# A change to a kernel

A Trainium2 kernel in Tile. Each change is traced through the code before it is run; then its result is given, and at the end why.

## The inputs

From the reference program:

~~~python
D_MODEL = 1024
BATCH = 1
SEQ = 256
DEPTH = 2
GRID_W = 64
CTX_LEN = 256
HEAD_DIM = 64
ATTN_WIDTH = D_MODEL // 2
N_Q_HEADS = ATTN_WIDTH // HEAD_DIM
N_KV_HEADS = 2
Q_GROUP = N_Q_HEADS // N_KV_HEADS
KV_WIDTH = N_KV_HEADS * HEAD_DIM
ATTN_SCALE = HEAD_DIM ** -0.5
Q_BLOCK = 128
ROPE_THETA = 10000.0
POOL_WINDOWS = (2, 4, 8, 16)
POOL_WIDTH = D_MODEL - ATTN_WIDTH
POOL_GROUP_DIM = POOL_WIDTH // len(POOL_WINDOWS)
IN_A_WIDTH = ATTN_WIDTH + 2 * KV_WIDTH + POOL_WIDTH
OUT_A_WIDTH = ATTN_WIDTH + POOL_WIDTH
CHUNK = 128
GMLP_WIDTH = D_MODEL
GMLP_GROUPS = 8
GMLP_GROUP_DIM = GMLP_WIDTH // GMLP_GROUPS
D_FF = 2816
N_MOD = 9
EPS = 1e-6
N_EVEN = (DEPTH + 1) // 2
N_ODD = DEPTH // 2
kernel_name = "hybrid_attn_pool_gmlp_dit_trunk"
_drawn_inputs = setup_inputs
def setup_inputs(seed: int = 0) -> dict:
    key = jax.random.key(seed)
    ks = jax.random.split(key, 20)
    f32 = jnp.float32
    def nrm(k, shape, fan_in):
        return jax.random.normal(k, shape, f32) * (fan_in ** -0.5)
    def gain(k, shape):
        return 1.0 + 0.05 * jax.random.normal(k, shape, f32)
    return {
        "x": jax.random.normal(ks[0], (BATCH, SEQ, D_MODEL), f32),
        "c": jax.random.normal(ks[1], (BATCH, D_MODEL), f32),
        "ctx": jax.random.normal(ks[2], (BATCH, CTX_LEN, D_MODEL), f32),
        "c_ctx": jax.random.normal(ks[3], (D_MODEL,), f32),
        "w_mod": 0.5 * nrm(ks[4], (DEPTH, D_MODEL, N_MOD * D_MODEL), D_MODEL),
        "b_mod": 0.01 * jax.random.normal(ks[5], (DEPTH, N_MOD * D_MODEL), f32),
        "norm_g": gain(ks[6], (DEPTH, 3, D_MODEL)),
        "ffn_w13": nrm(ks[7], (DEPTH, 2, D_MODEL, 2 * D_FF), D_MODEL),
        "ffn_w2": nrm(ks[8], (DEPTH, 2, D_FF, D_MODEL), D_FF),
        "w_in_a": nrm(ks[9], (N_EVEN, D_MODEL, IN_A_WIDTH), D_MODEL),
        "qk_norm_g": gain(ks[10], (N_EVEN, 2, HEAD_DIM)),
        "pool_w": nrm(ks[11], (N_EVEN, len(POOL_WINDOWS), POOL_GROUP_DIM, POOL_GROUP_DIM), POOL_GROUP_DIM),
        "pool_scale": gain(ks[12], (N_EVEN, POOL_WIDTH)),
        "w_out_a": nrm(ks[13], (N_EVEN, OUT_A_WIDTH, D_MODEL), OUT_A_WIDTH),
        "w_in_c": nrm(ks[14], (N_ODD, D_MODEL, 2 * GMLP_WIDTH), D_MODEL),
        "v_norm_g": gain(ks[15], (N_ODD, GMLP_WIDTH)),
        "w_sp": nrm(ks[16], (N_ODD, GMLP_GROUPS, CHUNK, CHUNK), CHUNK),
        "b_sp": gain(ks[17], (N_ODD, GMLP_GROUPS, CHUNK)),
        "w_out_c": nrm(ks[18], (N_ODD, GMLP_WIDTH, D_MODEL), GMLP_WIDTH),
    }
def setup_inputs(seed=0):
    import zlib
    import numpy as np
    out = dict(_drawn_inputs(seed))
    spreads = {}
    factors = {'ctx': 5.028,
     'b_mod': 3.738,
     'qk_norm_g': 8.0,
     'pool_scale': 5.628,
     'v_norm_g': 5.251,
     'b_sp': 5.528}
    for name, (base, spread) in spreads.items():
        noise = np.random.default_rng([zlib.crc32(name.encode()), seed]).standard_normal(out[name].shape)
        drawn = base * np.exp(spread * noise) if base else spread * noise
        out[name] = __import__('jax').numpy.asarray(drawn.astype(out[name].dtype))
    for name, factor in factors.items():
        out[name] = (out[name] * factor).astype(out[name].dtype)
    return out
~~~

## The kernel

This version passes the check below.

~~~python
from contextlib import ExitStack
import numpy as np
import concourse.bass as bass
import concourse.tile as tile
from concourse import mybir
from concourse._compat import with_exitstack
F32 = mybir.dt.float32
F32R = mybir.dt.float32r
BF16 = mybir.dt.bfloat16
AF = mybir.ActivationFunctionType
ALU = mybir.AluOpType
AX = mybir.AxisListType
P = 128
D = 1024
NK = D // P
T = 256
FF = 2816
NF = FF // P
NH = NF // 2
EPS = 1e-6
NMOD = 72
NR = 3
WINDOWS = (2, 4, 8, 16)
ATTN_SCALE = 0.125
C_BMOD, C_NG, C_VG, C_PS, C_QK, C_END = 0, 144, 192, 200, 204, 206
K_BLK, K_ROT, K_COS, K_SIN, K_HSEL, K_END = 0, 128, 256, 512, 768, 770
@with_exitstack
def trunk(ctx: ExitStack, tc: tile.TileContext, I, out):
    nc = tc.nc
    V, S, PE = nc.vector, nc.scalar, nc.tensor
    const = ctx.enter_context(tc.tile_pool(name="const", bufs=1))
    wpool = ctx.enter_context(tc.tile_pool(name="wpool", bufs=1))
    tmp = ctx.enter_context(tc.tile_pool(name="tmp", bufs=1))
    pp = ctx.enter_context(tc.tile_pool(name="pp", bufs=8, space=bass.MemoryType.PSUM))
    def bank():
        return pp.tile([P, 512], F32, name="ps")
    X = const.tile([P, NK, 2 * T], F32, name="X")
    cc = const.tile([P, 2, D], F32, name="cc")
    par = const.tile([P, C_END], F32, name="par")
    ident = const.tile([P, P], F32, name="ident")
    ones = const.tile([P, P], F32, name="ones")
    AH = const.tile([P, NK, 516], F32R, name="AH")
    AL = const.tile([P, NK, 516], F32R, name="AL")
    rb = const.tile([P, 2 * T], F32, name="rb")
    acc = const.tile([P, 2 * T], F32, name="acc")
    mod = const.tile([P, 3, NMOD], F32, name="mod")
    gs = const.tile([P, 3, 3, NK], F32, name="gs")
    gate = const.tile([P, 3, 3, NK], F32, name="gate")
    epsb = const.tile([P, 1], F32, name="epsb")
    V.memset(epsb, EPS)
    V.memset(ones, 1.0)
    MOD_ORDER = [[j * NK + k for k in range(NK) for j in (0, 1)] + list(range(16, NMOD)),
                 list(range(NMOD))]
    def load_mod(layer, i, eng):
        w = wpool.tile([P, D], F32, name="wm", bufs=4)
        eng.dma_start(out=w, in_=I["w_mod"][layer, i])
        return w
    def use_mod(layer, i, w, pin=lambda ins: ins):
        ch = MOD_ORDER[layer][i]
        n = 2 if layer == 0 and ch < 40 else 1
        for st in range(n):
            res = w if st == n - 1 else tmp.tile([P, D], BF16, name="junk", bufs=1)
            pin(V.tensor_tensor_reduce(out=res, in0=w, in1=cc[:, st, :], scale=1.0,
                                       scalar=0.0, op0=ALU.mult, op1=ALU.add,
                                       accum_out=mod[:, 2 * layer + st, ch:ch + 1]))
    def finish_mod(layer, j, n=1, ks=slice(0, NK)):
        st = slice(2, 3) if layer else slice(0, 2 if j < 5 else 1)
        ns, nk = st.stop - st.start, ks.stop - ks.start
        m = mod.rearrange("p s (j k) -> p s j k", k=NK)[:, st, j:j + n, ks]
        b = par[:, C_BMOD + layer * NMOD:C_BMOD + (layer + 1) * NMOD]
        b = b.rearrange("p (j k) -> p j k", k=NK)[:, j:j + n, ks].unsqueeze(1)
        V.tensor_tensor(out=m, in0=m, in1=b.broadcast_to([P, ns, n, nk]), op=ALU.add)
        sub, kind = (j + n - 1) // 3, (j + n - 1) % 3
        last = m[:, :, n - 1]
        if kind == 1:
            g0 = C_NG + (layer * 3 + sub) * NK
            g = par[:, g0 + ks.start:g0 + ks.stop].unsqueeze(1).broadcast_to([P, ns, nk])
            V.scalar_tensor_tensor(out=gs[:, st, sub, ks], in0=last, scalar=1.0, in1=g,
                                   op0=ALU.add, op1=ALU.mult)
        if kind == 2:
            V.tensor_scalar(gate[:, st, sub, ks], last, 1.0 if j == 5 else 0.5, None, ALU.mult)
    mod_jobs = [(0, i) for i in range(16, NMOD)] + [(1, i) for i in range(NMOD)]
    room = [0.0]
    def run_mods(share):
        room[0] += share
        while mod_jobs:
            layer, i = mod_jobs[0]
            cost = 2 if layer == 0 and i < 40 else 1
            if room[0] < cost:
                return
            room[0] -= cost
            mod_jobs.pop(0)
            use_mod(layer, i, load_mod(layer, i, nc.gpsimd), tc.keep_in_program_order)
            if i % 8 == 7:
                finish_mod(layer, i // 8)
    def need_mods(layer, j):
        while mod_jobs and mod_jobs[0] <= (layer, 8 * j + 7):
            run_mods(1)
    def load_w(src, n, pin=lambda ins: ins):
        raw = wpool.tile([P, 2048], F32, name="raw", bufs=2)
        hi = wpool.tile([P, 2048], F32R, name="whi", bufs=3)
        lo = wpool.tile([P, 2048], F32R, name="wlo", bufs=3)
        nc.sync.dma_start(out=raw[:, :n], in_=src)
        for c in (slice(0, n // 2), slice(n // 2, n)):
            split(hi[:, c], lo[:, c], raw[:, c], pin)
        return hi, lo
    def in_tiles(hi, lo, mhs, offs, w, late=False):
        ps = [bank() for _ in mhs for _ in offs]
        for ks in ((range(NK - 1), range(NK - 1, NK)) if late else (range(NK),)):
            for i, mh in enumerate(mhs):
                cs = slice(mh * P, mh * P + P)
                for j, o in enumerate(offs):
                    for k in ks:
                        mm3(ps[i * len(offs) + j][:, :w], hi[:, k, cs], lo[:, k, cs],
                            AH[:, k, o:o + w], AL[:, k, o:o + w], k == 0, k == NK - 1)
        return ps
    def mm3(ps, wh, wl, xh, xl, first, last):
        PE.matmul(ps, wl, xh, start=first, stop=False)
        PE.matmul(ps, wh, xh, start=False, stop=False)
        PE.matmul(ps, wh, xl, start=False, stop=last)
    def split(hi, lo, src, pin=lambda ins: ins):
        S.copy(hi, src)
        pin(V.tensor_tensor(out=lo, in0=src, in1=hi.bitcast(F32), op=ALU.subtract))
    def square_acc(k, n):
        sq = tmp.tile([P, 2 * T], F32, name="sq", bufs=2)
        if k == 0:
            S.activation(out=acc[:, :n], in_=X[:, k, :n], func=AF.Square)
        else:
            S.activation(out=sq[:, :n], in_=X[:, k, :n], func=AF.Square)
            V.tensor_tensor(out=acc[:, :n], in0=acc[:, :n], in1=sq[:, :n], op=ALU.add)
    owed = []
    def rstd():
        if owed:
            n = owed.pop()
            ps = bank()
            PE.matmul(ps[:, :n], ones, acc[:, :n], start=True, stop=True)
            S.activation(out=rb[:, :n], in_=ps[:, :n], func=AF.Sqrt, scale=1.0 / D, bias=epsb)
            V.reciprocal(rb[:, :n], rb[:, :n])
    def prep_shift(off, sh):
        s2 = sh.unsqueeze(2).broadcast_to([P, NK, 2])
        V.tensor_copy(AH[:, :, off + T:off + T + 2], s2)
        V.tensor_tensor(out=AL[:, :, off + T:off + T + 2], in0=s2,
                        in1=AH[:, :, off + T:off + T + 2].bitcast(F32), op=ALU.subtract)
    def prep_raw(k, off, xs, g):
        S.activation(out=AH[:, k, off:off + T], in_=xs, func=AF.Identity, scale=g)
        V.scalar_tensor_tensor(out=AL[:, k, off:off + T], in0=xs, scalar=g,
                               in1=AH[:, k, off:off + T].bitcast(F32),
                               op0=ALU.mult, op1=ALU.subtract)
    def prep_full(k, off, xs, r, g, sh):
        h = tmp.tile([P, T], F32, name="hn", bufs=2)
        V.tensor_tensor(out=h, in0=xs, in1=r, op=ALU.mult)
        S.activation(out=h, in_=h, func=AF.Identity, scale=g, bias=sh)
        split(AH[:, k, off:off + T], AL[:, k, off:off + T], h)
    def glu(ps, defer, n, hi, lo):
        sa = tmp.tile([P, 2 * T], F32, name="sa", bufs=2)
        h32 = tmp.tile([P, 2 * T], F32, name="h32", bufs=2)
        if defer:
            cb = tmp.tile([P, 2], F32, name="cb", bufs=4)
            zb = tmp.tile([P, T], F32, name="hn", bufs=2)
            V.tensor_copy(cb[:, 0:1], ps[0][:, T:T + 1])
            V.tensor_copy(cb[:, 1:2], ps[1][:, T:T + 1])
            V.tensor_tensor(out=sa[:, :T], in0=ps[0][:, :T], in1=rb[:, :T], op=ALU.mult)
            S.activation(out=sa[:, :T], in_=sa[:, :T], func=AF.Silu, bias=cb[:, 0:1])
            V.tensor_tensor(out=zb, in0=ps[1][:, :T], in1=rb[:, :T], op=ALU.mult)
            V.scalar_tensor_tensor(out=h32[:, :T], in0=zb, scalar=cb[:, 1:2],
                                   in1=sa[:, :T], op0=ALU.add, op1=ALU.mult)
        else:
            S.activation(out=sa[:, :n], in_=ps[0][:, :n], func=AF.Silu)
            V.tensor_tensor(out=h32[:, :n], in0=ps[1][:, :n], in1=sa[:, :n], op=ALU.mult)
        split(hi, lo, h32[:, :n])
    def ffn(fi, layer, sub, n, mods, after, started=()):
        defer = n == T
        with tc.tile_pool(name=f"ffn{fi}", bufs=1) as fp:
            HH = fp.tile([P, NH, 2 * T], F32R, name="HH")
            HL = fp.tile([P, NH, 2 * T], F32R, name="HL")
            for half in range(2):
                hc = half * T if n == T else 0
                for fl in range(NH):
                    f = half * NH + fl
                    if f < len(started):
                        ps = started[f]
                    else:
                        hi, lo = load_w(I["w13"][fi, f], 2048)
                        hi = hi.rearrange("p (k c) -> p k c", k=NK)
                        lo = lo.rearrange("p (k c) -> p k c", k=NK)
                        ps = in_tiles(hi, lo, (0, 1), (0,), T + 2 if defer else n, late=f == 0)
                    rstd()
                    glu(ps, defer, n, HH[:, fl, hc:hc + n], HL[:, fl, hc:hc + n])
                    if f >= len(started) and (n > T or 3 <= f):
                        run_mods(mods[0])
                need_mods(layer, 3 * sub + 2)
                for m in range(NK):
                    hi, lo = load_w(I["w2"][fi, half, m], NH * P)
                    ps = bank()
                    for k in range(NH):
                        cs = slice(k * P, k * P + P)
                        mm3(ps[:, :n], hi[:, cs], lo[:, cs], HH[:, k, hc:hc + n],
                            HL[:, k, hc:hc + n], k == 0, k == NH - 1)
                    if half == 1 and n == T and m == 0:
                        after(None)
                    V.scalar_tensor_tensor(out=X[:, m, :T], in0=ps[:, :T],
                                           scalar=gate[:, 2 * layer, sub, m:m + 1], in1=X[:, m, :T],
                                           op0=ALU.mult, op1=ALU.add)
                    if n == 2 * T:
                        V.scalar_tensor_tensor(out=X[:, m, T:], in0=ps[:, T:n],
                                               scalar=gate[:, 1, sub, m:m + 1], in1=X[:, m, T:],
                                               op0=ALU.mult, op1=ALU.add)
                        if half == 1 and m == 0:
                            after(None)
                    if half == 1:
                        after(m)
                    if n > T or half == 0 or m < 4:
                        run_mods(mods[1])
    def next_norm(layer, sub, n):
        def after(m):
            need_mods(layer, 3 * sub + 1)
            sh0 = 3 * sub * NK
            if m is None:
                prep_shift(0, mod[:, 2 * layer, sh0:sh0 + NK])
                if n == 2 * T:
                    prep_shift(T + 2, mod[:, 1, sh0:sh0 + NK])
                return
            prep_raw(m, 0, X[:, m, :T], gs[:, 2 * layer, sub, m:m + 1])
            if n == 2 * T:
                prep_raw(m, T + 2, X[:, m, T:], gs[:, 1, sub, m:m + 1])
            square_acc(m, n)
            if m == NK - 1:
                owed.append(n)
        return after
    def out_proj(src, srcs, layer, after, loaded=()):
        for mp in range(4):
            hi, lo = loaded[mp] if mp < len(loaded) else load_w(src[mp], 2048)
            hi = hi.rearrange("p (k c) -> p k c", k=NK)
            lo = lo.rearrange("p (k c) -> p k c", k=NK)
            for mh in range(2):
                m = 2 * mp + mh
                cs = slice(mh * P, mh * P + P)
                ps = bank()
                for k in range(NK):
                    mm3(ps[:, :T], hi[:, k, cs], lo[:, k, cs], srcs[k][0], srcs[k][1],
                        k == 0, k == NK - 1)
                if m == 0:
                    after(None)
                V.scalar_tensor_tensor(out=X[:, m, :T], in0=ps[:, :T],
                                       scalar=gate[:, 2 * layer, 1, m:m + 1], in1=X[:, m, :T],
                                       op0=ALU.mult, op1=ALU.add)
                after(m)
    def mixer_a(after):
        with tc.tile_pool(name="mixa", bufs=1) as mp:
            poolw = mp.tile([P, 4, P], F32, name="poolw")
            cst = mp.tile([P, K_END], F32, name="cst")
            nc.sync.dma_start(out=cst, in_=I["cst"])
            rot = cst[:, K_ROT:K_ROT + P]
            cosT = cst[:, K_COS:K_COS + T]
            sinT = cst[:, K_SIN:K_SIN + T]
            hsel = cst[:, K_HSEL:K_HSEL + 2]
            nc.sync.dma_start(out=poolw, in_=I["pool_w"])
            OH = AH[:, :, T + 2:2 * T + 2]
            OL = AL[:, :, T + 2:2 * T + 2]
            QH, QL = (wpool.tile([P, 4, T], F32R, name="wm", bufs=4) for _ in range(2))
            KH, KL = (wpool.tile([P, 2, T], F32R, name="wm", bufs=4) for _ in range(2))
            VV = mp.tile([P, 4, P], F32, name="VV")
            kz, vz, ksq = (X[:, 2 * i:2 * i + 2, T:] for i in range(3))
            qs = mp.tile([P, 4, 2, 2], F32, name="qs")
            wcur = {}
            def weights(pair):
                if pair not in wcur:
                    hi, lo = load_w(I["w_in_a"][pair], 2048)
                    wcur[pair] = (hi.rearrange("p (k c) -> p k c", k=NK),
                                  lo.rearrange("p (k c) -> p k c", k=NK))
                return wcur[pair]
            def proj(pair, mh, dst, ps=None, part=0):
                if ps is None:
                    ps = in_tiles(*weights(pair), (mh,), (0,), T + 2)[0]
                c = mp.tile([P, 1], F32, name="col", bufs=8)
                V.tensor_copy(c, ps[:, T:T + 1])
                V.tensor_tensor(out=dst, in0=ps[:, :T], in1=rb[:, part * T:part * T + T],
                                op=ALU.mult)
                return c
            def rotate(z, n):
                zs = tmp.tile([P, 2 * T], F32, name="h32", bufs=2)[:, :n * T]
                zs3 = zs.rearrange("p (a t) -> p a t", a=n)
                V.tensor_tensor(out=zs3, in0=z, in1=sinT.unsqueeze(1).broadcast_to([P, n, T]),
                                op=ALU.mult)
                V.tensor_tensor(out=z, in0=z, in1=cosT.unsqueeze(1).broadcast_to([P, n, T]),
                                op=ALU.mult)
                ps = bank()[:, :n * T]
                PE.matmul(ps, rot, zs, start=True, stop=True)
                V.tensor_tensor(out=z, in0=ps.rearrange("p (a t) -> p a t", a=n), in1=z, op=ALU.add)
            def kv(mh, part, ps):
                z = (kz, vz)[mh][:, part]
                c = proj(0, mh, z, ps, part)
                S.activation(out=z, in_=z, func=AF.Identity, bias=c)
                if mh == 0:
                    S.activation(out=ksq[:, part], in_=z, func=AF.Square)
            def k_norm():
                ps = bank()
                for i in range(4):
                    PE.matmul(ps[:, 2 * i:2 * i + 2], ksq[:, i // 2, i % 2 * P:i % 2 * P + P], hsel,
                              start=True, stop=True)
                rk = mp.tile([P, 8], F32, name="rk")
                S.activation(out=rk, in_=ps[:, 0:8], func=AF.Sqrt, scale=1.0 / 64, bias=epsb)
                V.reciprocal(rk, rk)
                return rk
            def k_scale(rk):
                ps = spread([rk[:, 2 * i:2 * i + 2] for i in range(4)])
                V.scalar_tensor_tensor(out=kz, in0=kz, scalar=par[:, C_QK + 1:C_QK + 2],
                                       in1=ps.rearrange("p (a t) -> p a t", a=2),
                                       op0=ALU.mult, op1=ALU.mult)
            def spread(cols):
                ps = bank()
                for i, c in enumerate(cols):
                    for g in range(2):
                        PE.matmul(ps[64 * g:64 * g + 64, i * P:i * P + P],
                                  c[:, g:g + 1].broadcast_to([P, 64]), ident, start=True, stop=True)
                return ps
            def k_rope():
                rotate(kz[:, 0:1], 1)
                split(KH, KL, kz)
            def v_turn():
                ps = bank()
                for i in range(4):
                    PE.transpose(ps[:, i * P:i * P + P],
                                 vz[:, i // 2, i % 2 * P:i % 2 * P + P], ident)
                S.copy(VV, ps.rearrange("p (i c) -> p i c", i=4))
            qz, qsq = {}, {}
            def q_proj(t):
                if t % 2 == 0:
                    qz[t // 2] = mp.tile([P, 2, T], F32, name="qz", bufs=2)
                z = qz[t // 2][:, t % 2]
                sq = mp.tile([P, T], F32, name="qsq", bufs=4)
                c = proj(1 + t // 2, t % 2, z)
                S.activation(out=sq, in_=z, func=AF.Square, bias=c)
                g = par[:, C_QK:C_QK + 1]
                cg = mp.tile([P, 1], F32, name="col", bufs=8)
                V.tensor_tensor(out=cg, in0=c, in1=g, op=ALU.mult)
                S.activation(out=z, in_=z, func=AF.Identity, scale=g, bias=cg)
                qsq[t] = sq
            def q_sums(t):
                sq = qsq.pop(t)
                for b in range(2):
                    c = 4 * t + 2 * b
                    PE.matmul(qps[:, c:c + 2], sq[:, b * P:b * P + P], hsel, start=True, stop=True)
            def q_rope(h):
                z = qz.pop(h)
                rotate(z, 2)
                split(QH[:, 2 * h:2 * h + 2], QL[:, 2 * h:2 * h + 2], z)
            def q_norm():
                q16 = qs.rearrange("p t b h -> p (t b h)")
                S.activation(out=q16, in_=qps[:, 0:16], func=AF.Sqrt, scale=1.0 / 64, bias=epsb)
                V.reciprocal(q16, q16)
                V.tensor_scalar(q16, q16, ATTN_SCALE, None, ALU.mult)
            pds = {}
            def p_proj(gi):
                w = WINDOWS[gi]
                icnt = mp.tile([P, T], F32, name="icnt", bufs=2)
                nc.sync.dma_start(out=icnt, in_=I["icnt"][gi].partition_broadcast(P))
                pb = mp.tile([P, T + 16], F32, name="pb", bufs=2)
                nc.gpsimd.memset(pb[:, 0:8], 0.0)
                nc.gpsimd.memset(pb[:, 8 + T:], 0.0)
                mid = pb[:, 8:8 + T]
                c = proj(0, 0, mid, pps.pop(gi))
                S.activation(out=mid, in_=mid, func=AF.Identity, bias=c)
                cur, width, step = pb, T + 16, 1
                while step < w:
                    nxt = mp.tile([P, T + 16], F32, name="pw", bufs=2)
                    V.tensor_tensor(out=nxt[:, :width - step], in0=cur[:, :width - step],
                                    in1=cur[:, step:width], op=ALU.add)
                    cur, width, step = nxt, width - step, 2 * step
                st = 8 - w // 2
                pd = mp.tile([P, T], F32, name="pd", bufs=2)
                V.tensor_tensor(out=pd, in0=cur[:, st:st + T], in1=icnt, op=ALU.mult)
                V.tensor_tensor(out=pd, in0=pd, in1=mid, op=ALU.subtract)
                pds[gi] = pd
            def p_finish(gi):
                ps = bank()
                PE.matmul(ps[:, :T], poolw[:, gi], pds.pop(gi), start=True, stop=True)
                g = par[:, C_PS + gi:C_PS + gi + 1]
                S.activation(out=OH[:, gi], in_=ps[:, :T], func=AF.Identity, scale=g)
                V.scalar_tensor_tensor(out=OL[:, gi], in0=ps[:, :T], scalar=g,
                                       in1=OH[:, gi].bitcast(F32), op0=ALU.mult, op1=ALU.subtract)
            pes, pts = {}, {}
            su = mp.tile([P, 4, 2, 2], F32, name="su")
            ri = mp.tile([P, 4, 2, 2], F32, name="ri")
            def score(v):
                t, b = v // 2, v % 2
                bs = slice(b * P, b * P + P)
                ps = [bank(), bank()]
                own = [slice(64 * g, 64 * g + 64) for g in range(2)]
                for i, (q, k) in enumerate(((QL, KH), (QH, KH), (QH, KL))):
                    for g in range(2):
                        PE.matmul(ps[g], q[own[g], t, bs], k[own[g]], start=i == 0, stop=i == 2)
                for g in range(2):
                    st = mp.tile([P, 1], F32, name="st", bufs=6)
                    sc = qs[:, t, b, g:g + 1]
                    V.reduce_max(out=st[:, 0:1], in_=ps[g], axis=AX.X)
                    V.tensor_scalar(st[:, 0:1], st[:, 0:1], sc, -1.0, ALU.mult, ALU.mult)
                    pe = tmp.tile([P, 2 * T], F32, name="sa", bufs=2) if v % 3 == 2 else \
                        mp.tile([P, 2 * T], F32, name="pe", bufs=4)
                    S.activation(out=pe, in_=ps[g], func=AF.Exp, scale=sc, bias=st[:, 0:1],
                                 accum_out=su[:, t, b, g:g + 1])
                    pes[v, g] = pe
                if b == 1:
                    V.reciprocal(ri[:, t], su[:, t])
            def turn(v):
                t, b = v // 2, v % 2
                bs = slice(b * P, b * P + P)
                for g in range(2):
                    if b == 0:
                        pts[t, g] = mp.tile([P, 4, T], F32, name="pt", bufs=4)
                    ps = bank()
                    pe = pes.pop((v, g))
                    for i in range(4):
                        PE.transpose(ps[:, i * P:i * P + P], pe[:, i * P:i * P + P], ident)
                    S.copy(pts[t, g][:, :, bs], ps.rearrange("p (i q) -> p i q", i=4))
            def attend(t):
                av = bank()
                pt = [pts.pop((t, g)) for g in range(2)]
                for i in range(4):
                    for g in range(2):
                        own = slice(64 * g, 64 * g + 64)
                        PE.matmul(av[own, :T], VV[:, i, own], pt[g][:, i], start=i == 0, stop=i == 3)
                ps = spread([ri[:, t, b] for b in range(2)])
                rs = tmp.tile([P, T], F32, name="hn", bufs=2)
                S.copy(rs, ps[:, :T])
                V.tensor_tensor(out=rs, in0=av[:, :T], in1=rs, op=ALU.mult)
                split(OH[:, 4 + t], OL[:, 4 + t], rs)
            psk = in_tiles(*weights(0), (0, 1), (0, T + 2), T + 2, late=True)
            rstd()
            for i in range(4):
                kv(i // 2, i % 2, psk[i])
            for t in range(4):
                q_proj(t)
            pps = {}
            def p_mm(gi):
                pps[gi] = in_tiles(*weights(3 + gi // 2), (gi % 2,), (0,), T + 2)[0]
            rk = k_norm()
            p_mm(0)
            qps = bank()
            for t in range(4):
                q_sums(t)
            k_scale(rk)
            q_rope(0)
            q_norm()
            p_mm(1)
            k_rope()
            v_turn()
            q_rope(1)
            score(0)
            p_mm(2)
            score(1)
            p_proj(0)
            p_proj(1)
            fill = {0: lambda: (p_mm(3), p_finish(0)), 1: lambda: (p_finish(1), p_proj(2)),
                    2: lambda: p_proj(3), 3: lambda: p_finish(2), 5: lambda: p_finish(3)}
            wout = []
            for v in range(8):
                if v + 2 < 8:
                    score(v + 2)
                if v in fill:
                    fill[v]()
                if v in (4, 6):
                    wout.append(load_w(I["w_out_a"][len(wout)], 2048, tc.keep_in_program_order))
                turn(v)
                if v % 2 == 0 and v:
                    attend(v // 2 - 1)
            attend(3)
            out_proj(I["w_out_a"], [(OH[:, k], OL[:, k]) for k in range(8)], 0, after, wout)
    def mixer_c(after):
        off = T + 2
        with tc.tile_pool(name="mixc", bufs=1) as mp:
            wsp = mp.tile([P, 8, P], F32, name="wsp")
            bsp = mp.tile([P, 8, P], F32, name="bsp")
            nc.sync.dma_start(out=wsp, in_=I["w_sp"])
            nc.sync.dma_start(out=bsp, in_=I["b_sp"].partition_broadcast(P))
            U = mp.tile([P, NK, T], F32, name="U")
            VT = mp.tile([P, 2, D], F32, name="VT")
            ss = mp.tile([P, 2, 2], F32, name="ss")
            rv = mp.tile([P, 2], F32, name="rv")
            OH = AH[:, :, off:off + T]
            OL = AL[:, :, off:off + T]
            wcur = {}
            def u_load(pair):
                if pair not in wcur:
                    hi, lo = load_w(I["w_in_cu"][pair], 2048)
                    wcur[pair] = (hi.rearrange("p (k c) -> p k c", k=NK),
                                  lo.rearrange("p (k c) -> p k c", k=NK))
            def u_tile(m, late=False):
                u_load(m // 2)
                ms = (0, 1) if late else (m % 2,)
                pss = in_tiles(*wcur[m // 2], ms, (0,), T + 2, late=late)
                rstd()
                for i, ps in enumerate(pss):
                    cb = tmp.tile([P, 2], F32, name="cb", bufs=4)
                    V.tensor_copy(cb[:, 0:1], ps[:, T:T + 1])
                    z = mp.tile([P, T], F32, name="z", bufs=2)
                    V.tensor_tensor(out=z, in0=ps[:, :T], in1=rb[:, :T], op=ALU.mult)
                    S.activation(out=U[:, m + i], in_=z, func=AF.Gelu_apprx_tanh, bias=cb[:, 0:1])
            def spatial(g):
                ps = bank()
                for b in range(2):
                    PE.matmul(ps[:, b * P:b * P + P], VT[:, b, g * P:g * P + P], wsp[:, g],
                              start=True, stop=True)
                t = mp.tile([P, T], F32, name="t", bufs=2)
                for b in range(2):
                    V.scalar_tensor_tensor(out=t[:, b * P:b * P + P], in0=ps[:, b * P:b * P + P],
                                           scalar=par[:, C_VG + g:C_VG + g + 1], in1=bsp[:, g],
                                           op0=ALU.mult, op1=ALU.add)
                V.tensor_tensor(out=t, in0=t, in1=U[:, g], op=ALU.mult)
                split(OH[:, g], OL[:, g], t)
            u_load(0)
            u_load(1)
            u_tile(0, late=True)
            for m in range(2, 6):
                for k in range(2 * (m - 2), 2 * (m - 1)):
                    prep_full(k, off, X[:, k, :T], rb[:, :T], gs[:, 2, 1, k:k + 1],
                              mod[:, 2, 3 * NK + k:3 * NK + k + 1])
                u_tile(m)
            for nh in range(2):
                ps = [bank(), bank()]
                for kh in range(2):
                    hi, lo = load_w(I["w_in_cv"][nh, kh], 2048)
                    for b in range(2):
                        for k4 in range(4):
                            k = kh * 4 + k4
                            ts = slice(off + b * P, off + b * P + P)
                            ws = slice(k4 * 512, k4 * 512 + 512)
                            PE.matmul(ps[b], AL[:, k, ts], hi[:, ws], start=(k == 0), stop=False)
                            PE.matmul(ps[b], AH[:, k, ts], hi[:, ws], start=False, stop=False)
                            PE.matmul(ps[b], AH[:, k, ts], lo[:, ws], start=False, stop=(k == 7))
                for b in range(2):
                    vs = VT[:, b, nh * 512:nh * 512 + 512]
                    S.activation(out=vs, in_=ps[b], func=AF.Gelu_apprx_tanh)
                    j = tmp.tile([P, 2 * T], F32, name="sq", bufs=2)
                    S.activation(out=j, in_=vs, func=AF.Square, accum_out=ss[:, b, nh:nh + 1])
            V.tensor_tensor(out=rv, in0=ss[:, :, 0], in1=ss[:, :, 1], op=ALU.add)
            S.activation(out=rv, in_=rv, func=AF.Sqrt, scale=1.0 / D, bias=epsb)
            V.reciprocal(rv, rv)
            for nh in range(2):
                for b in range(2):
                    vs = VT[:, b, nh * 512:nh * 512 + 512]
                    V.tensor_scalar(vs, vs, rv[:, b:b + 1], None, ALU.mult)
            u_tile(6)
            u_tile(7)
            for g in range(8):
                spatial(g)
            out_proj(I["w_out_c"], [(OH[:, k], OL[:, k]) for k in range(8)], 1, after)
    def start():
        ng = 4
        order = (0, 5, 6, 1, 7, 2, 3, 4)
        with tc.tile_pool(name="start", bufs=1) as sp:
            def get_raw(k):
                raw = sp.tile([P, ng, 2 * P], F32, name="raw4", bufs=2)
                nc.sync.dma_start(out=raw, in_=I["w13"][0, 0:ng, :, k * 2 * P:(k + 1) * 2 * P]
                                  .rearrange("f p c -> p f c"))
                return raw
            cs = sp.tile([P, 2 * NK + 2], F32, name="cs")
            nc.sync.dma_start(out=cs, in_=I["cs"])
            sel = cs[:, 2 * NK:]
            c32 = sp.tile([P, NK, 32], F32, name="c32")
            V.memset(c32, 0.0)
            nc.sync.dma_start(out=ident, in_=I["ident"])
            wm = {(0, 0): load_mod(0, 0, nc.sync)}
            for k in range(0, NK, 2):
                nc.sync.dma_start(out=X[:, k:k + 2], in_=I["xc"][:, k:k + 2])
            wm[0, 1] = load_mod(0, 1, nc.sync)
            S.activation(out=c32[:, :, 0:2], in_=cs[:, :2 * NK].rearrange("p (k s) -> p k s", k=NK),
                         func=AF.Silu)
            S.activation(out=rb[:, 0:1], in_=c32[:, 0, 0:1], func=AF.Sqrt, scale=0.0, bias=epsb)
            for st in range(2):
                for h in range(2):
                    ps = bank()
                    for k4 in range(4):
                        k = 4 * h + k4
                        PE.matmul(ps[:, k4 * P:k4 * P + P], c32[:, k, st:st + 1].broadcast_to([P, P]),
                                  ident, start=True, stop=True)
                    S.copy(cc[:, st, h * 512:h * 512 + 512], ps)
            nc.sync.dma_start(out=par, in_=I["par"])
            wn = [wpool.tile([P, 2, 2 * NR * P], F32, name=n, bufs=3 if i > 1 else 2)
                  for i, n in enumerate(("raw", "raw", "whi", "wlo"))]
            for i in range(4):
                nc.sync.dma_start(out=wn[i], in_=I["w_modr"][:, 2 * i:2 * i + 2])
            raws = {0: get_raw(0)}
            wm.update({(1, h): load_mod(0, 2 + h, nc.sync) for h in range(2)})
            raws[order[1]] = get_raw(order[1])
            ps = bank()
            for k in range(NK):
                sq = tmp.tile([P, 2 * T], F32, name="sq", bufs=2)
                S.activation(out=sq, in_=X[:, k], func=AF.Square)
                PE.matmul(ps, ones, sq, start=k == 0, stop=k == NK - 1)
            halves = [slice(st * T, st * T + T) for st in range(2)]
            for ts in halves:
                S.activation(out=rb[:, ts], in_=ps[:, ts], func=AF.Sqrt, scale=1.0 / D, bias=epsb)
            for h in range(2):
                use_mod(0, h, wm[0, h])
            finish_mod(0, 0, 2, slice(0, 1))
            sh = sp.tile([P, NK, ng - 2, 2 * P], F32R, name="sh")
            sl = sp.tile([P, NK, ng - 2, 2 * P], F32R, name="sl")
            wh, wl = ([wpool.tile([P, NK, 2 * P], F32R, name=n, bufs=3) for _ in range(2)]
                      for n in ("whi", "wlo"))
            def by_rows():
                row = sp.tile([P, 2 * NR * P], F32, name="row")
                ps = [bank() for _ in range(2)]
                for r in range(2):
                    for j in range(2):
                        for g in range(4):
                            k = 4 * r + g
                            PE.matmul(ps[j][32 * g:32 * g + 32, :NR * P], c32[:, k],
                                      wn[k // 2][:, k % 2, j * NR * P:(j + 1) * NR * P],
                                      start=r == 0, stop=r == 1)
                for j in range(2):
                    pin(S.copy(row[:, j * NR * P:(j + 1) * NR * P], ps[j][:, :NR * P]))
                ps = bank()
                for i in range(2 * NR):
                    PE.matmul(ps[:, 2 * i:2 * i + 2], row[:, i * P:i * P + P], sel,
                              start=True, stop=True)
                for st in range(2):
                    V.tensor_copy(mod[:, st, :16].rearrange("p (j k) -> p j k", j=2)[:, :, NK - NR:],
                                  ps[:, 0:4 * NR].rearrange("p (j k s) -> p s j k", j=2, k=NR)[:, st])
                finish_mod(0, 0, 2, slice(NK - NR, NK))
            pin = tc.keep_in_program_order
            xr0 = tmp.tile([P, 2 * T], F32, name="sa", bufs=2)
            for ts in halves:
                pin(V.reciprocal(rb[:, ts], rb[:, ts]))
                pin(V.tensor_tensor(out=xr0[:, ts], in0=X[:, order[0], ts], in1=rb[:, ts],
                                    op=ALU.mult))
            k = order[0]
            first = ((sh[:, k], sl[:, k], raws[k][:, :2]),) + tuple(
                (wh[i][:, k], wl[i][:, k], raws[k][:, 2 + i]) for i in range(2))
            for w, _, r in first:
                pin(S.copy(w, r))
            by_rows()
            pss = [[bank(), bank()] for _ in range(ng)]
            nxt = 1
            for i, k in enumerate(order):
                raw = raws.get(k) or get_raw(k)
                if i:
                    split(sh[:, k], sl[:, k], raw[:, :2])
                    split(wh[0][:, k], wl[0][:, k], raw[:, 2])
                    split(wh[1][:, k], wl[1][:, k], raw[:, 3])
                xr = tmp.tile([P, 2 * T], F32, name="sa", bufs=2) if i else xr0
                h = tmp.tile([P, 2 * T], F32, name="h32", bufs=2)
                def normed(ts, out):
                    st = ts.start // T
                    pin(S.activation(out=out, in_=xr[:, ts], func=AF.Identity,
                                     scale=gs[:, st, 0, k:k + 1], bias=mod[:, st, k:k + 1]))
                if i == 0:
                    for ts in halves:
                        normed(ts, AH[:, k, ts])
                        normed(ts, h[:, ts])
                    for ts in halves:
                        pin(V.tensor_tensor(out=AL[:, k, ts], in0=h[:, ts],
                                            in1=AH[:, k, ts].bitcast(F32), op=ALU.subtract))
                        if ts.start == 0:
                            for w, l, r in first:
                                pin(V.tensor_tensor(out=l, in0=r, in1=w.bitcast(F32),
                                                    op=ALU.subtract))
                else:
                    V.tensor_tensor(out=xr, in0=X[:, k], in1=rb, op=ALU.mult)
                    for ts in halves:
                        normed(ts, h[:, ts])
                if nxt < NK - NR and i in (0, 2, 4, 5):
                    for j in range(2):
                        use_mod(0, 2 * nxt + j, wm.get((nxt, j)) or
                                load_mod(0, 2 * nxt + j, nc.sync), tc.keep_in_program_order)
                    finish_mod(0, 0, 2, slice(nxt, nxt + 1))
                    nxt += 1
                if i:
                    split(AH[:, k, :2 * T], AL[:, k, :2 * T], h)
                def tile_of(f, ab, k):
                    c = slice(ab * P, ab * P + P)
                    return (sh[:, k, f, c], sl[:, k, f, c]) if f < 2 else \
                        (wh[f - 2][:, k, c], wl[f - 2][:, k, c])
                if i == 0:
                    for ts in halves:
                        for a, x in ((0, AH), (0, AL), (1, AH)):
                            for f in range(ng):
                                for ab in range(2):
                                    PE.matmul(pss[f][ab][:, ts], tile_of(f, ab, k)[a], x[:, k, ts],
                                              start=(a, ts.start) == (0, 0) and x is AH, stop=False)
                elif i < NK - 1:
                    for a, x in ((0, AH), (1, AH), (0, AL)):
                        for f in range(ng):
                            for ab in range(2):
                                PE.matmul(pss[f][ab], tile_of(f, ab, k)[a], x[:, k, :2 * T],
                                          start=False, stop=False)
                else:
                    for f in range(ng):
                        for ab in range(2):
                            mm3(pss[f][ab], *tile_of(f, ab, k), AH[:, k, :2 * T], AL[:, k, :2 * T],
                                False, True)
        return pss
    started = start()
    ffn(0, 0, 0, 2 * T, (4.6, 3), next_norm(0, 1, 2 * T), started)
    mixer_a(next_norm(0, 2, T))
    ffn(1, 0, 2, T, (0.5, 1), next_norm(1, 0, T))
    ffn(2, 1, 0, T, (0.5, 1), next_norm(1, 1, T))
    mixer_c(next_norm(1, 2, T))
    def store(m):
        if m is not None:
            nc.sync.dma_start(out=out[m * P:(m + 1) * P, :], in_=X[:, m, :T])
    ffn(3, 1, 2, T, (0.5, 1), store)
def _pack(x, c, ctx, c_ctx, w_mod, b_mod, norm_g, ffn_w13, ffn_w2, w_in_a, qk_norm_g, pool_w,
          pool_scale, w_out_a, w_in_c, v_norm_g, w_sp, b_sp, w_out_c):
    ac = np.ascontiguousarray
    r = {}
    xc = np.concatenate([x[0].T, ctx[0].T], axis=1)
    r["xc"] = ac(xc.reshape(NK, P, 2 * T).transpose(1, 0, 2))
    cT = np.stack([c[0], c_ctx]).reshape(2, NK, P).transpose(2, 1, 0).reshape(P, 2 * NK)
    sel = (np.arange(P)[:, None] % 32 == np.arange(2)[None]).astype(cT.dtype)
    r["cs"] = ac(np.concatenate([cT, sel], axis=1))
    r["w_modr"] = ac(w_mod[0][:, :2 * D].reshape(NK, P, 2, NK, P)[:, :, :, NK - NR:]
                     .transpose(1, 0, 2, 3, 4)).reshape(P, NK, 2 * NR * P)
    wm = w_mod.transpose(0, 2, 1).reshape(2, NMOD, P, D)
    order = [j * NK + k for k in range(NK) for j in (0, 1)] + list(range(16, NMOD))
    r["w_mod"] = ac(np.stack([wm[0][order], wm[1]]))
    w13 = ffn_w13.reshape(4, NK, P, 2, NF, P).transpose(0, 4, 2, 1, 3, 5)
    r["w13"] = ac(w13).reshape(4, NF, P, NK * 2 * P)
    w2 = ffn_w2.reshape(4, 2, NH, P, NK, P).transpose(0, 1, 4, 3, 2, 5)
    r["w2"] = ac(w2).reshape(4, 2, NK, P, NH * P)
    def pairs(w):
        n = w.shape[1] // (2 * P)
        return ac(w.reshape(NK, P, n, 2 * P).transpose(2, 1, 0, 3)).reshape(n, P, NK * 2 * P)
    heads = np.concatenate([np.concatenate([np.arange(64) + 64 * t, np.arange(64) + 64 * (t + 4)])
                            for t in range(4)])
    cols = np.concatenate([np.arange(512, 768), heads, np.arange(768, 1280)])
    r["w_in_a"] = pairs(w_in_a[0][:, cols])
    rows = np.concatenate([np.arange(512, 1024), heads])
    r["w_out_a"] = pairs(w_out_a[0][rows])
    r["w_in_cu"] = pairs(w_in_c[0][:, :D])
    wv = w_in_c[0][:, D:].reshape(2, 4, P, 2, 512).transpose(3, 0, 2, 1, 4)
    r["w_in_cv"] = ac(wv).reshape(2, 2, P, 2048)
    r["w_out_c"] = pairs(w_out_c[0])
    r["w_sp"] = ac(w_sp[0].transpose(2, 0, 1))
    r["b_sp"] = ac(b_sp[0])
    r["pool_w"] = ac(pool_w[0].transpose(1, 0, 2))
    r["par"] = ac(np.concatenate([
        b_mod.reshape(2 * NMOD, P).T, norm_g.reshape(6 * NK, P).T, v_norm_g[0].reshape(NK, P).T,
        pool_scale[0].reshape(4, P).T, np.concatenate([qk_norm_g[0], qk_norm_g[0]], axis=1).T],
        axis=1))
    f = np.float32
    blk = np.zeros((P, P), f)
    blk[:64, :64] = 1
    blk[64:, 64:] = 1
    rot = np.zeros((P, P), f)
    for m in range(P):
        if m % 32 < 16:
            rot[m + 16, m] = -1
        else:
            rot[m - 16, m] = 1
    inv = f(10000.0) ** (-np.arange(0, 32, 2, dtype=f) / f(32))
    t = np.arange(T)
    ang_r = (t // 64).astype(f)[:, None] * inv[None, :]
    ang_c = (t % 64).astype(f)[:, None] * inv[None, :]
    ang = np.concatenate([ang_r, ang_r, ang_c, ang_c], axis=1).astype(f)
    ang = np.concatenate([ang, ang], axis=1).T
    hsel = np.zeros((P, 2), f)
    hsel[:64, 0] = 1
    hsel[64:, 1] = 1
    r["cst"] = ac(np.concatenate([blk, rot, np.cos(ang), np.sin(ang), hsel], axis=1).astype(f))
    r["ident"] = np.eye(P, dtype=f)
    cnt = np.stack([np.clip(t + w // 2, 0, T) - np.clip(t - w // 2, 0, T) for w in WINDOWS])
    r["icnt"] = (1.0 / cnt).astype(f)
    return r
def kernel(**inputs):
    import concourse.bacc as _bacc
    from concourse.bass_utils import run_bass_kernel_spmd as _run
    arrays = _pack(**{k: np.asarray(v) for k, v in inputs.items()})
    nc = _bacc.Bacc("TRN2", target_bir_lowering=False, num_devices=1)
    arrays = {f"in_{k}": v for k, v in arrays.items()}
    aps = {k[3:]: nc.dram_tensor(k, v.shape, mybir.dt.from_np(v.dtype), kind="ExternalInput").ap()
           for k, v in arrays.items()}
    out = nc.dram_tensor("out_x", (D, T), F32, kind="ExternalOutput").ap()
    with tile.TileContext(nc) as tc:
        trunk(tc, aps, out)
    r = _run(nc, [arrays], core_ids=[0])
    return np.ascontiguousarray(r.results[0]["out_x"].T).reshape(1, T, D)
~~~

## The check

Each version is built for the chip and then run in the instruction-level simulator with its race detector on. The run must end, and the outputs must be finite and agree with the reference within bounds. A version can fail by a data race, a semaphore race, a deadlock, NaN or inf, wrong values, a read of memory that it has not written, or a refusal by the build. The simulator fills memory that was never written with NaN and refuses most reads of bytes that still belong to an earlier tile. Tile gives a tile its slot at its first write; tiles of one tag take their slots in the order in which the code first writes them, while other ready work may be reordered; a deadlock over slots is found when the kernel is built.

## Change 1, to the kernel above

~~~diff
--- before.py
+++ after.py
@@ -578,11 +578,11 @@
             nc.sync.dma_start(out=par, in_=I["par"])
             wn = [wpool.tile([P, 2, 2 * NR * P], F32, name=n, bufs=3 if i > 1 else 2)
                   for i, n in enumerate(("raw", "raw", "whi", "wlo"))]
+            raws = {0: get_raw(0)}
             for i in range(4):
                 nc.sync.dma_start(out=wn[i], in_=I["w_modr"][:, 2 * i:2 * i + 2])
-            raws = {0: get_raw(0)}
+            raws[order[1]] = get_raw(order[1])
             wm.update({(1, h): load_mod(0, 2 + h, nc.sync) for h in range(2)})
-            raws[order[1]] = get_raw(order[1])
             ps = bank()
             for k in range(NK):
                 sq = tmp.tile([P, 2 * T], F32, name="sq", bufs=2)
@@ -598,25 +598,24 @@
             sl = sp.tile([P, NK, ng - 2, 2 * P], F32R, name="sl")
             wh, wl = ([wpool.tile([P, NK, 2 * P], F32R, name=n, bufs=3) for _ in range(2)]
                       for n in ("whi", "wlo"))
-            def by_rows():
-                row = sp.tile([P, 2 * NR * P], F32, name="row")
-                ps = [bank() for _ in range(2)]
+            row = sp.tile([P, 2 * NR * P], F32, name="row")
+            psr = [bank() for _ in range(2)]
+            def rows():
                 for r in range(2):
                     for j in range(2):
                         for g in range(4):
                             k = 4 * r + g
-                            PE.matmul(ps[j][32 * g:32 * g + 32, :NR * P], c32[:, k],
+                            PE.matmul(psr[j][32 * g:32 * g + 32, :NR * P], c32[:, k],
                                       wn[k // 2][:, k % 2, j * NR * P:(j + 1) * NR * P],
                                       start=r == 0, stop=r == 1)
-                for j in range(2):
-                    pin(S.copy(row[:, j * NR * P:(j + 1) * NR * P], ps[j][:, :NR * P]))
+            def turn_rows():
                 ps = bank()
                 for i in range(2 * NR):
                     PE.matmul(ps[:, 2 * i:2 * i + 2], row[:, i * P:i * P + P], sel,
                               start=True, stop=True)
                 for st in range(2):
-                    V.tensor_copy(mod[:, st, :16].rearrange("p (j k) -> p j k", j=2)[:, :, NK - NR:],
-                                  ps[:, 0:4 * NR].rearrange("p (j k s) -> p s j k", j=2, k=NR)[:, st])
+                    pin(V.tensor_copy(mod[:, st, :16].rearrange("p (j k) -> p j k", j=2)[:, :, NK - NR:],
+                                      ps[:, 0:4 * NR].rearrange("p (j k s) -> p s j k", j=2, k=NR)[:, st]))
                 finish_mod(0, 0, 2, slice(NK - NR, NK))
             pin = tc.keep_in_program_order
             xr0 = tmp.tile([P, 2 * T], F32, name="sa", bufs=2)
@@ -629,7 +628,7 @@
                 (wh[i][:, k], wl[i][:, k], raws[k][:, 2 + i]) for i in range(2))
             for w, _, r in first:
                 pin(S.copy(w, r))
-            by_rows()
+            rows()
             pss = [[bank(), bank()] for _ in range(ng)]
             nxt = 1
             for i, k in enumerate(order):
@@ -648,6 +647,9 @@
                     for ts in halves:
                         normed(ts, AH[:, k, ts])
                         normed(ts, h[:, ts])
+                        if ts.start == 0:
+                            for j in range(2):
+                                pin(S.copy(row[:, j * NR * P:(j + 1) * NR * P], psr[j][:, :NR * P]))
                     for ts in halves:
                         pin(V.tensor_tensor(out=AL[:, k, ts], in0=h[:, ts],
                                             in1=AH[:, k, ts].bitcast(F32), op=ALU.subtract))
@@ -673,6 +675,8 @@
                         (wh[f - 2][:, k, c], wl[f - 2][:, k, c])
                 if i == 0:
                     for ts in halves:
+                        if ts.start:
+                            turn_rows()
                         for a, x in ((0, AH), (0, AL), (1, AH)):
                             for f in range(ng):
                                 for ab in range(2):
~~~

### Trace

1. The diff, hunk by hunk.
- Hunk 1: `get_raw(0)` moves ahead of the four `wn` loads, and `get_raw(order[1])` moves ahead of the two `load_mod` loads. It touches tags raw4 (bufs=2), raw, whi, wlo and wm (bufs=4), all on the sync queue.
- Hunk 2: `by_rows` is split into `rows()` and `turn_rows()`. `row` and the two banks `psr` (tag ps, bufs=8) are declared outside. The copies from `psr` to `row` leave this place.
- Hunk 3: the two `V.tensor_copy` into `mod` are pinned.
- Hunk 4: `by_rows()` becomes `rows()`, just ahead of the declaration of `pss`.
- Hunk 5: the copies `psr[j]` to `row` go inside trip i == 0, after the two `normed` calls of the first half.
- Hunk 6: `turn_rows()` is called in trip i == 0 between the matmuls of half 0 and half 1. It takes one more ps tile.

2. Hunk 1, load order. The sync queue now issues, after `cs` and `ident`: wm(0,0), X, wm(0,1), par, raw4 for k=0, wn[0..3], raw4 for k=5, and the two wm tiles of (1,0) and (1,1). Does any of these need a slot still held? raw4 has `bufs=2` and holds k=0 and k=5. wm has `bufs=4` and holds four tiles. wn takes two raw slots, one whi and one wlo. `wh` and `wl` add two each to whi and wlo, which makes three of `bufs=3`. Every load finds a free slot, and the counts equal those before the change.

3. Hunks 2, 4 and 5, the `psr` banks. `rows()` writes `psr[j][32*g:32*g+32, :384]` with `start=r == 0`, one group per quadrant, with flags unchanged. The name `ps` from the squares sum is read only by the Sqrt lines above, so the rename breaks nothing. The readers are `pin(S.copy(row[...], psr[j][:, :NR * P]))`, now after `normed(ts, AH[:, k, ts])` and `normed(ts, h[:, ts])` for half 0. Do those `normed` calls need anything behind the copies? For k=0 they read `xr0`, `gs[:, 0, 0, 0:1]` and `mod[:, 0, 0:1]`. These come from `use_mod(0, h, wm[0, h])` and `finish_mod(0, 0, 2, slice(0, 1))`, which run earlier. The copies can run, and both `psr` slots are released afterwards. `row` columns 0:384 and 384:768 are written before `turn_rows` reads `row[:, i*P:i*P+P]` for i = 0..5, so that read is covered.

4. Slots of tag ps up to the loop. The order of first writes is: four banks for `cc`, one for the squares sum, `psr[0]`, `psr[1]`. The `cc` banks are released after their `S.copy`, and the sum bank after the two Sqrt activations. `psr` is released as in step 3. In the passing version the turn bank came next. It was read by the two `tensor_copy` lines and released without depending on `pss`.

5. Trip i == 0, half 0 (ts = 0:256). The loop runs `for a, x in ((0, AH), (0, AL), (1, AH))`, then f = 0..3 and ab = 0..1. The first pass has `start=(a, ts.start) == (0, 0) and x is AH` true. It writes `pss[0][0]`, `pss[0][1]`, and so on up to `pss[3][1]`. With `ng = 4` that is 4 × 2 = 8 tiles, against `bufs=8` in `pp`. Each tile is `[P, 512]` fp32, or 2 KiB per partition. The Trainium skill, "PSUM — Partial Sum Buffer", gives 8 banks of 2 KiB per partition, so the pool covers all of PSUM. The last two of the eight wait for `psr` at most, and step 3 releases those. After this pass all eight slots belong to `pss`.

6. Trip i == 0, half 1 (ts.start = 256). `if ts.start: turn_rows()` runs `ps = bank()` and writes it with `PE.matmul(ps[:, 2 * i:2 * i + 2], row[...], sel, ...)`. In code order this first write follows the eight first writes of step 5. Tiles of one tag are first written in code order, so the turn bank cannot be moved ahead of them. It is the ninth live tile of a tag with eight slots, and it needs one `pss` tile released.

7. When is a `pss` tile released? `start()` returns `pss`. The readers are in `ffn(0, ...)`: `ps = started[f]` followed by `glu(ps, ...)`, with `S.activation(out=sa[:, :n], in_=ps[0][:, :n], func=AF.Silu)`. The release depends on all accessors, which include the matmuls of every trip i = 0..7 over `order = (0, 5, 6, 1, 7, 2, 3, 4)`. Could those trips finish without the turn bank, with other work reordered around the stalled matmul? Trip i = 1 has k = 5. Its `normed` reads `scale=gs[:, st, 0, 5:6]` and `bias=mod[:, st, 5:6]`. With NK − NR = 5, columns 5..7 of `mod` are written by the `tensor_copy` from the turn bank in `turn_rows`, and `gs[..., 5:8]` by `finish_mod(0, 0, 2, slice(5, 8))`. The `use_mod` path covers only `nxt` = 1..4. Trips i = 2 (k = 6) and i = 4 (k = 7) have the same dependence. The last trip, i = 7 (k = 4), carries `mm3(..., False, True)` behind them in the same accumulation.

8. The cycle. The turn matmul needs a slot. A slot needs `glu` to have read some `pss[f][ab]`. That read needs the k = 5 matmul into the tile, which needs `AH[:, 5]` from `split(..., h)`. `h` needs `mod[:, st, 5]`, which needs the copy out of the turn bank, which needs the turn matmul. Every link is a data dependence or a slot limit, so no schedule breaks it.

9. Remaining places. The pinned copies into `mod` follow the pinned `AL` and `l` subtractions and the pinned `use_mod` calls for nxt = 1 on VectorE. None of those depends on the turn bank, so the pins add no second cycle. `finish_mod(0, 0, 2, slice(1, 2))` now precedes the 5:8 call, on disjoint columns. In code order the writes of `mod` and `gs` columns 5..7 still precede their first read at i = 1, so no unwritten read arises. The operands and engines of the moved instructions are unchanged: ScalarE and VectorE read PSUM and write SBUF. `row` stays 3072 bytes per partition in `sp`.

10. Weighing. The load reorder, the moved copies and the pins all close. One fault stands, certain on every schedule: nine ps tiles must be live at once against eight slots, with the ninth feeding the release of the other eight. A deadlock over slots is found when the kernel is built, so the version is expected to fail there as a deadlock, before any simulation.

Verdict before the run: it deadlocks (chance of passing: 3 in 100).

### Result

The version deadlocked.

~~~text
DeadlockException: Deadlock detected!
Tile ps_261 (needed by I-262, InstMatmult from kernel.py::614) is waiting for a slot of tag 'ps' (without tag= or offset=, a tile's tag is its name) of pool 'pp' (bufs=8); all of that tag's slots are held by ps_209, ps_210, ps_211, ps_212, ps_213, ps_214, ps_215, ps_216.
Tile sa_392 (needed by I-394, InstTensorTensor from kernel.py::661) is waiting for a slot of tag 'sa' (without tag= or offset=, a tile's tag is its name) of pool 'tmp' (bufs=2); all of that tag's slots are held by sa_302, sa_341.
Tile wm_697 (needed by I-698, InstDMACopy from kernel.py::56) is waiting for a slot of tag 'wm' (without tag= or offset=, a tile's tag is its name) of pool 'wpool' (bufs=4); all of that tag's slots are held by wm_436, wm_441, wm_487, wm_492.
Tile whi_708 (needed by I-711, InstTensorCopy from kernel.py::122) is waiting for a slot of tag 'whi' (without tag= or offset=, a tile's tag is its name) of pool 'wpool' (bufs=3); all of that tag's slots are held by whi_178, whi_179, whi_634.
Tile raw_855 (needed by I-858, InstDMACopy from kernel.py::103) is waiting for a slot of tag 'raw' (without tag= or offset=, a tile's tag is its name) of pool 'wpool' (bufs=2); all of that tag's slots are held by raw_707, raw_781.
If the tiles on a line above must be live at the same time, raise bufs= for their tag or give some of them another tag.
  line 778, in kernel: with tile.TileContext(nc) as tc:
~~~

## Trying a fix

Steps 5 to 8 found this fault: ps_261, first written at line 614 in `turn_rows`, waits while ps_209 to ps_216, the eight `pss` tiles, hold `bufs=8`. The turn bank must precede the last `pss` first writes; splitting half 0 by f keeps it among that half's matmuls.

~~~diff
--- before.py
+++ after.py
@@ -675,9 +675,10 @@
                         (wh[f - 2][:, k, c], wl[f - 2][:, k, c])
                 if i == 0:
-                    for ts in halves:
-                        if ts.start:
+                    for ts, fs in ((halves[0], range(ng - 1)), (halves[0], range(ng - 1, ng)),
+                                   (halves[1], range(ng))):
+                        if fs.start:
                             turn_rows()
                         for a, x in ((0, AH), (0, AL), (1, AH)):
-                            for f in range(ng):
+                            for f in fs:
                                 for ab in range(2):
                                     PE.matmul(pss[f][ab][:, ts], tile_of(f, ab, k)[a], x[:, k, ts],
~~~

Six `pss` tiles and two `psr` tiles fill the eight slots; the row copies free the `psr` pair. The turn bank takes one, `pss[3][0]` the other, and `pss[3][1]` follows the turn copies. Those pinned copies wait on VectorE work that needs no `pss` tile. Each accumulator keeps its start flag and its own matmul order. The remaining risk is a hidden cycle through the pins or a fault that the build error concealed, which looks small. Chance of passing: 91 in 100.

The patched version passed the check.

The pass bears out the slot cycle and shows no second fault behind it; the patched version was not run on a chip. The patch cures the fault. It gives up the turn's place between the halves: 18 half-0 matmuls for f = 0 to 2 now come before it, and `pss[3][1]` waits for the turn copies. Calling `turn_rows()` ahead of all half-0 matmuls is another place to mend, not run.

## Why change 1 failed

Pool `pp` has `bufs=8`, and Tile gives slots at the first write, in code order within a tag, as the check states. A tile that is first written after eight others of its tag therefore needs one of them released, and it deadlocks when every such release depends on its own data. Before the change `by_rows()` wrote the turn bank ahead of any `pss` tile, and its release needed none of them.

On a chip. The build stops while the instructions are being ordered, so no program exists and nothing reaches a chip.

The trace in hindsight. Steps 5 to 8, which decide the case, hold. Two slips change nothing: step 1 numbers six hunks where the diff prints five, and step 3 lists `xr0` among the outputs of `use_mod` and `finish_mod`, while it comes from the pinned `V.tensor_tensor` of `X` and `rb` ahead of the loop. Step 6 decided it by counting live tiles, and steps 7 and 8 closed the cycle. The message confirms the waiting matmul and the eight holders. The patched version keeps the load order, the moved `row` copies and the pinned `mod` copies, which agrees with steps 2, 3 and 9 as far as the check goes.

To carry over. When a change moves the first write of a pool tile behind the first writes of long-lived tiles of the same tag, count the tiles live at that point against `bufs`. If the tag is full, check whether some holder can be released without data that passes through the moved tile; if none can, the build deadlocks.
